# Reordering the up-projection sets so early-started and plain sets alternate, with weight preparation, operand sums and the mean-square work moved in time and between engines

A Trainium2 kernel in Tile, reviewed for correctness before it was run.

## The reference

~~~python
import math
import jax, jax.numpy as jnp
from jax import lax
import numpy as np
D_MODEL = 1024
BATCH = 1
SEQ = 1024
DEPTH = 1
DEC_BATCH = 1
DEC_SEQ = 32
PAST_LEN = 256
CHUNK = 64
N_HEADS = 8
HEAD_DIM = 64
SB_WIDTH = N_HEADS * HEAD_DIM
CONV_WIDTH = 512
CONV_K = 3
PLE_DIM = 256
D_FF = 4 * D_MODEL
Q_BLOCK = 128
EPS = 1e-6
SPLITS = tuple(int(s) for s in np.cumsum([SB_WIDTH, SB_WIDTH, SB_WIDTH, CONV_WIDTH, CONV_WIDTH, CONV_WIDTH, D_MODEL]))
N_PROJ = 3 * SB_WIDTH + 3 * CONV_WIDTH + 2 * D_MODEL
kernel_name = "stick_breaking_shortconv_griffin_step"
def rmsnorm(x, g):
    xf = x.astype(jnp.float32)
    y = xf * lax.rsqrt(jnp.mean(xf * xf, axis=-1, keepdims=True) + EPS)
    return y.astype(x.dtype) * g
def stick_breaking(q, k, v, q_pos, k_pos):
    scale = 1.0 / math.sqrt(HEAD_DIM)
    z = jnp.einsum('bqhd,bkhd->bhqk', q.astype(jnp.float32), k.astype(jnp.float32)) * scale
    mask = k_pos[None, :] < q_pos[:, None]
    log_1m = jnp.where(mask, jax.nn.log_sigmoid(-z), 0.0)
    tail = lax.cumsum(log_1m, axis=3, reverse=True) - log_1m
    a = jnp.where(mask, jnp.exp(jax.nn.log_sigmoid(z) + tail), 0.0)
    out = jnp.einsum('bhqk,bkhd->bqhd', a, v.astype(jnp.float32))
    return out.astype(v.dtype)
def sb_prompt(q, k, v):
    b, t, h, d = q.shape
    nb = t // Q_BLOCK
    qb = q.reshape(b, nb, Q_BLOCK, h, d).swapaxes(0, 1)
    pos = jnp.arange(t, dtype=jnp.int32).reshape(nb, Q_BLOCK)
    kpos = jnp.arange(t, dtype=jnp.int32)
    out = lax.map(lambda a: stick_breaking(a[0], k, v, a[1], kpos), (qb, pos))
    return out.swapaxes(0, 1).reshape(b, t, h, d)
def causal_conv(u, buf, w):
    t = u.shape[1]
    up = jnp.concatenate([buf, u], axis=1)
    y = sum(w[j] * up[:, j:j + t] for j in range(CONV_K))
    return y, up[:, -(CONV_K - 1):]
def layer(x, p, attend, conv_buf, g_mix, w_in, conv_w, w_attn_out, w_conv_out, w_o,
          g_ffn, w_up, w_down, g_ple, w_ple_gate, w_ple):
    b, t, _ = x.shape
    h = rmsnorm(x, g_mix)
    proj = h @ w_in
    q, k, v, cb, cc, cx, ga, gc = jnp.split(proj, SPLITS, axis=-1)
    q = q.reshape(b, t, N_HEADS, HEAD_DIM)
    k = k.reshape(b, t, N_HEADS, HEAD_DIM)
    v = v.reshape(b, t, N_HEADS, HEAD_DIM)
    y_attn = attend(q, k, v).reshape(b, t, SB_WIDTH) @ w_attn_out
    conv_out, new_buf = causal_conv(cc * cx, conv_buf, conv_w)
    y_conv = (cb * conv_out) @ w_conv_out
    merged = jax.nn.sigmoid(ga) * y_attn + jax.nn.sigmoid(gc) * y_conv
    x = x + merged @ w_o
    f = jnp.square(jax.nn.relu(rmsnorm(x, g_ffn) @ w_up)) @ w_down
    x = x + f
    x = x + jax.nn.sigmoid(rmsnorm(x, g_ple) @ w_ple_gate) * (p @ w_ple)
    return x, k, v, new_buf
def setup_inputs(seed: int = 0) -> dict:
    key = jax.random.key(seed)
    ks = jax.random.split(key, 24)
    f32 = jnp.float32
    n = lambda k, shape, s: jax.random.normal(k, shape, f32) * s
    return {
        "x_prompt": n(ks[0], (BATCH, SEQ, D_MODEL), 1.0),
        "x_sample": n(ks[1], (DEC_BATCH, DEC_SEQ, D_MODEL), 1.0),
        "p_prompt": n(ks[2], (DEPTH, BATCH, SEQ, PLE_DIM), 1.0),
        "p_sample": n(ks[3], (DEPTH, DEC_BATCH, DEC_SEQ, PLE_DIM), 1.0),
        "cache_k": n(ks[4], (DEPTH, DEC_BATCH, PAST_LEN, N_HEADS, HEAD_DIM), 1.0),
        "cache_v": n(ks[5], (DEPTH, DEC_BATCH, PAST_LEN, N_HEADS, HEAD_DIM), 1.0),
        "cache_conv": n(ks[6], (DEPTH, DEC_BATCH, CONV_K - 1, CONV_WIDTH), 1.0),
        "g_mix": 1.0 + n(ks[7], (DEPTH, D_MODEL), 0.02),
        "w_in": n(ks[8], (DEPTH, D_MODEL, N_PROJ), D_MODEL ** -0.5),
        "conv_w": n(ks[9], (DEPTH, CONV_K, CONV_WIDTH), CONV_K ** -0.5),
        "w_attn_out": n(ks[10], (DEPTH, SB_WIDTH, D_MODEL), SB_WIDTH ** -0.5),
        "w_conv_out": n(ks[11], (DEPTH, CONV_WIDTH, D_MODEL), CONV_WIDTH ** -0.5),
        "w_o": n(ks[12], (DEPTH, D_MODEL, D_MODEL), D_MODEL ** -0.5),
        "g_ffn": 1.0 + n(ks[13], (DEPTH, D_MODEL), 0.02),
        "w_up": n(ks[14], (DEPTH, D_MODEL, D_FF), D_MODEL ** -0.5),
        "w_down": n(ks[15], (DEPTH, D_FF, D_MODEL), D_FF ** -0.5),
        "g_ple": 1.0 + n(ks[16], (DEPTH, D_MODEL), 0.02),
        "w_ple_gate": n(ks[17], (DEPTH, D_MODEL, D_MODEL), D_MODEL ** -0.5),
        "w_ple": n(ks[18], (DEPTH, PLE_DIM, D_MODEL), PLE_DIM ** -0.5),
        "g_final": 1.0 + n(ks[19], (D_MODEL,), 0.02),
    }
def reference(x_prompt, x_sample, p_prompt, p_sample, cache_k, cache_v, cache_conv,
              g_mix, w_in, conv_w, w_attn_out, w_conv_out, w_o,
              g_ffn, w_up, w_down, g_ple, w_ple_gate, w_ple, g_final):
    xp, xs = x_prompt, x_sample
    kp_l, vp_l, cp_l, ks_l, vs_l, cs_l = [], [], [], [], [], []
    for i in range(DEPTH):
        w = (g_mix[i], w_in[i], conv_w[i], w_attn_out[i], w_conv_out[i], w_o[i],
             g_ffn[i], w_up[i], w_down[i], g_ple[i], w_ple_gate[i], w_ple[i])
        buf0 = jnp.zeros((xp.shape[0], CONV_K - 1, CONV_WIDTH), xp.dtype)
        xp, kp, vp, cp = layer(xp, p_prompt[i], sb_prompt, buf0, *w)
        ck, cv = cache_k[i], cache_v[i]
        past = ck.shape[1]
        def sb_sample(q, k, v, ck=ck, cv=cv, past=past):
            t = q.shape[1]
            kk = jnp.concatenate([ck, k], axis=1)
            vv = jnp.concatenate([cv, v], axis=1)
            q_pos = past + jnp.arange(t, dtype=jnp.int32)
            k_pos = jnp.arange(past + t, dtype=jnp.int32)
            return stick_breaking(q, kk, vv, q_pos, k_pos)
        xs, ks_, vs_, cs = layer(xs, p_sample[i], sb_sample, cache_conv[i], *w)
        kp_l.append(kp); vp_l.append(vp); cp_l.append(cp)
        ks_l.append(ks_); vs_l.append(vs_); cs_l.append(cs)
    y_prompt = rmsnorm(xp, g_final)
    y_sample = rmsnorm(xs, g_final)
    return (y_prompt, y_sample,
            jnp.stack(kp_l), jnp.stack(vp_l), jnp.stack(cp_l),
            jnp.stack(ks_l), jnp.stack(vs_l), jnp.stack(cs_l))
_drawn_inputs = setup_inputs
def setup_inputs(seed=0):
    import zlib
    import numpy as np
    out = dict(_drawn_inputs(seed))
    spreads = {}
    factors = {'g_ffn': 3.448, 'g_ple': 8.0, 'g_final': 2.839}
    for name, (base, spread) in spreads.items():
        noise = np.random.default_rng([zlib.crc32(name.encode()), seed]).standard_normal(out[name].shape)
        drawn = base * np.exp(spread * noise) if base else spread * noise
        out[name] = __import__('jax').numpy.asarray(drawn.astype(out[name].dtype))
    for name, factor in factors.items():
        out[name] = (out[name] * factor).astype(out[name].dtype)
    return out
~~~

## The kernel before

This version passed the check below.

Parts that the change does not touch are left out, as marked.

~~~python
from contextlib import ExitStack
from functools import partial
import concourse.bass as bass
import concourse.tile as tile
from concourse import mybir
from concourse.masks import make_identity
from concourse._compat import with_exitstack
F32 = mybir.dt.float32
F32R = mybir.dt.float32r
AF = mybir.ActivationFunctionType
ALU = mybir.AluOpType
PSUM = bass.MemoryType.PSUM
P = 128
D = 1024
KD = D // P
SEQ = 1024
DEC = 32
T = SEQ + DEC
TT = T // 3
NTT = 3
PAST = 256
NH = 8
HD = 64
SB = 512
CW = 512
PLE = 256
DFF = 4096
NSET_ = DFF // (2 * P)
EPS = 1e-6
HALVES = ("B11", "B21", "B22", "T1", "T2", "T3", "T4")
NBUF = 34
RB = 4
EB = 4
POOL_Y = (4, 5)
SHB = 4
AT1 = (5, 4, 6, 8, 10, 12)
NEARLY = 4
AT2 = (4, 6, 8, 10, 12, 15)
AT_IN = (4, 8, 10, 12, 14, 18)
READY = (8, 9, 10, 11, 12, 13)
CFILL = 4
ORDER = "LSAFBFG"
START = 2.5
MM = {mybir.EngineType.Activation, mybir.EngineType.PE, mybir.EngineType.DVE, mybir.EngineType.Pool}
@with_exitstack
def tile_step(
    ctx: ExitStack,
    tc: tile.TileContext,
    xf, xr_, pT, ckT, cache_v, vecs,
    w_in, w_attn_out, w_conv_out, w_o, w_up, w_down, w_ple_gate, w_ple,
    y_main, y_last, k_out, v_out, v_sample, conv_out,
):
    nc = tc.nc
    cpool = ctx.enter_context(tc.tile_pool(name="cpool", bufs=1))
    bpool = ctx.enter_context(tc.tile_pool(name="bpool", bufs=NBUF))
    wraw = ctx.enter_context(tc.tile_pool(name="wraw", bufs=RB))
    wsp = ctx.enter_context(tc.tile_pool(name="wsp", bufs=2))
    dpool = ctx.enter_context(tc.tile_pool(name="dpool", bufs=1, space=bass.MemoryType.DRAM))
    def blk(name, dt=F32, shape=None):
        return bpool.tile(shape or [P, T], dt, tag="B", name=name)
    ts = [slice(t * TT, (t + 1) * TT) for t in range(NTT)]
    ident = cpool.tile([P, P], F32, name="ident")
    make_identity(nc, ident)
    ones = cpool.tile([P, P], F32, name="ones")
    nc.vector.memset(ones, 1.0)
    eps_t = cpool.tile([P, 1], F32, name="eps_t")
    nc.vector.memset(eps_t, EPS)
    keep = cpool.tile([P, DEC], F32, name="keep")
    drop = cpool.tile([P, DEC], F32, name="drop")
# ... lines 70 to 76 left out
    vecT = cpool.tile([P, 52], F32, name="vecT")
# ... lines 78 to 81 left out
    def raw_w(w, n, kb, name):
        raw = wraw.tile([P, kb, P], F32, tag="raw", name=f"raw_{name}")
        nc.sync.dma_start(raw, w[n])
        return raw
    def load_w(w, n, kb, name, raw=None):
        if raw is None:
            raw = raw_w(w, n, kb, name)
        hi = wsp.tile([P, kb, P], F32R, tag="whi", name=f"whi_{name}")
        lo = wsp.tile([P, kb, P], F32R, tag="wlo", name=f"wlo_{name}")
# ... lines 91 to 93 left out
    def gemm(ps, w, c0, xh, xl, cols, order=None):
        hi, lo = w
        order = order or range(len(xh))
        for k in order:
            wh, wl = hi[:, k, c0 : c0 + P], lo[:, k, c0 : c0 + P]
# ... lines 99 to 107 left out
    TH = T // 2
    TQ = TH // 2
    halves = [slice(0, TH), slice(TH, T)]
    quarters = [slice(t * TQ, (t + 1) * TQ) for t in range(4)]
    oper = {k: [None] * 4 for k in ("B11", "B12", "B21", "B22", "T1", "T2", "T3", "T4")}
    add, sub = ALU.add, ALU.subtract
    dve, pool = nc.vector.tensor_tensor, nc.gpsimd.tensor_tensor
    raws, ws, side = {}, {}, []
    wpool, pools, turn = [None], [], [0]
    spare_ps = []
    def group(name, n=TT):
# ... lines 119 to 122 left out
        return p_.tile([P, 384], F32, tag="g", name=name)[:, :n]
# ... lines 124 to 132 left out
    def half_w(src, name):
        h = wpool[0].tile([P, 4, P], F32R, tag="sh", name=f"sh{name}", bufs=SHB)
        nc.scalar.copy(h, src)
        l = wpool[0].tile([P, 4, P], F32R, tag="sl", name=f"sl{name}", bufs=SHB)
        dve(l, src, h.bitcast(F32), op=sub)
        return h, l
    def even_odd(w):
        return [tuple(x[:, i::2, :] for x in w) for i in range(2)]
    def fetch_pair(s_, w, n):
        raws[s_] = [raw_w(w, i, KD, f"{s_}_{i - n}") for i in (n, n + 1)]
    def prepare_plain(s_, i):
        w = load_w(None, 0, KD, f"{s_}_{i}", raw=raws[s_][i])
        ws.setdefault(s_, {}).update(zip(("A21", "A22") if i else ("A11", "A12"), even_odd(w)))
    def prepare(s_, at=(6, 8, 10, 12, 14, 18)):
        r1, r2 = raws.pop(s_)
        a11, a12, a21, a22 = r1[:, 0::2, :], r1[:, 1::2, :], r2[:, 0::2, :], r2[:, 1::2, :]
        s2, s3, s4 = (wpool[0].tile([P, 4, P], F32, tag="s", name=f"s{i}_{s_}", bufs=3) for i in (2, 3, 4))
        w = ws[s_] = {}
        def first():
            w.update(zip(("A11", "A12"), even_odd(load_w(None, 0, KD, f"{s_}", raw=r1))))
        def part(k, src):
            w[k] = half_w(src, f"{k}_{s_}")
        steps = {
            0: [partial(pool, s3, a11, a21, op=sub)],
            1: [partial(pool, a21, a21, a22, op=add)],
            2: [partial(pool, s2, a21, a11, op=sub)],
            3: [partial(pool, s4, s2, a12, op=sub)],
        }
        parts = [partial(part, k, x) for k, x in (("S1", a21), ("S2", s2), ("S3", s3), ("S4", s4), ("A22", a22))]
        for n, g in zip(at, [first] + parts):
            if g is not first or s_ not in held_p:
                steps.setdefault(n, []).append(g)
        for n in range(max(at) + 1):
            for f in steps.get(n, ()):
                f()
            yield
    held_p, c11 = {}, {}
    early_raw, early_w = {}, {}
    def early_fetch(s_, w, n):
        early_raw[s_] = raw_w(w, n, KD, f"e{s_}")
    def early_split(s_):
        early_w[s_] = even_odd(load_w(None, 0, KD, f"e{s_}", raw=early_raw.pop(s_)))
    def early_first(s_, t):
# ... lines 176 to 182 left out
    def products(name, terms, c, p_=None, ks=range(4), first=None, last=True):
# ... lines 184 to 187 left out
        for (wh, wl), b in terms:
            for k in ks:
                o, z = oper[b][k], last and n == len(ks) * len(terms) - 1
                on = dict(skip_group_check=not (new and last))
                nc.tensor.matmul(p_, wh[:, k, :], o[:, 0, c], start=new and n == 0, stop=False, **on)
                nc.tensor.matmul(p_, wh[:, k, :], o[:, 1, c], start=False, stop=False, **on)
                nc.tensor.matmul(p_, wl[:, k, :], o[:, 0, c], start=False, stop=z, **on)
                n += 1
        return p_
    def seven(s_, m1, m2, last, after=None):
        after = after or {}
        w = ws.pop(s_)
        u2, s5 = ([wpool[0].tile([P, TQ], F32, tag=k, name=f"{k}_{s_}{t}") for t in range(2)] for k in ("u2", "s5"))
# ... lines 201 to 204 left out
        def done(k):
            after.get(k, int)()
        if s_ in held_p:
            p1 = [held_p[s_][:, quarters[t]] for t in range(2)]
# ... lines 209 to 217 left out
        else:
            p1 = [wpool[0].tile([P, TQ], F32, tag="p1", name=f"p1_{s_}{t}") for t in range(2)]
# ... lines 220 to 231 left out
            for t, a, b in q:
                dve(m1[:, a], product("A12", "B21", t), p1[t], op=add)
                yield
            done("11")
        for t, a, b in q:
            product("S3", "T3", t, x[t])
            if s_ in held_p:
                dve(u2[t], u2[t], p1[t], op=add)
            dve(m2[:, b], x[t], s5[t], op=sub)
            yield
        done("22")
        for t, a, b in q:
            product("S4", "B22", t, z[t])
            dve(m1[:, b], u2[t], z[t], op=sub)
            yield
        done("12")
        for t, a, b in q:
            product("A22", "T4", t, x[t])
            if s_ in held_p:
                dve(m2[:, a], x[t], p1[t], op=add)
                last(m2, a)
            else:
                last(m2, a, x[t])
            yield
            if t == 0:
                done("near")
        held_p.pop(s_, None)
        done("21")
    def after(n, *gens):
        for _ in range(n):
            yield
        for g in gens:
            yield from g
    def call(f, *a):
        f(*a)
        yield
    def run(body):
        for _ in body:
            for g in list(side):
                if next(g, g) is g:
                    side.remove(g)
    goff = (3 * SB + 3 * CW) // P
    coff = 3 * SB // P
    SETS = [("g", 0), ("g", 2)] + [(nm, 0) for nm in ("cc", "cx", "cb", "q", "k", "v")] + [("g", 8)]
# ... lines 276 to 300 left out
    gps = ctx.enter_context(tc.tile_pool(name="gps", bufs=2, space=PSUM))
    tps = ctx.enter_context(tc.tile_pool(name="tps1", bufs=2, space=PSUM))
    c_in = ExitStack()
    wpool[0] = c_in.enter_context(tc.tile_pool(name="ipool", bufs=2))
    ips = c_in.enter_context(tc.tile_pool(name="ips", bufs=4, space=PSUM))
    pools[:] = [ips, gps, ips]
    rs = blk("rs")
    ssq = cpool.tile([P, 9], F32, name="ssq")
    rst = cpool.tile([P, 9], F32, name="rst")
# ... lines 310 to 317 left out
    def sums_x():
# ... lines 319 to 325 left out
        def t2(j):
            mix(x[j]["x11"], x[j]["x11"], g[j][0], x[j]["x22"], add)
        def t4(j):
            mix(x[j]["x21"], x[j]["x21"], g[j][1], x[j]["x11"], sub)
# ... lines 330 to 332 left out
        def each(f, js=range(4)):
            for j in js:
                f(j)
        near, far = (0, 1), (2, 3)
        each(scaled_t3, near)
        yield
        each(scaled_t3, far)
        each(t1)
        yield
        for k in ("T1", "T3"):
            parts(k, near)
            yield
            parts(k, far)
# ... lines 346 to 348 left out
        yield
        parts("T2", near)
        each(t4, near)
        yield
        parts("T2", far)
# ... lines 354 to 356 left out
        yield
        parts("T4", near)
        yield
        parts("T4", far)
    def spread(r9, dst, q0):
        w = min(3 * P, T - q0 * P)
        pr = tps.tile([P, 512], F32, tag="tp", name="pr")
        for i in range(q0, q0 + 3):
            n = P if i < 8 else DEC
            dg = cpool.tile([P, P], F32, tag="dg", name="dg", bufs=3)
# ... lines 367 to 387 left out
    gd = dpool.tile([16, P, T], F32, name="gd")
    NSET = DFF // (2 * P)
    NCH = 2
    NP_ = NSET // NCH
    md_ = {(k, c): dpool.tile([NP_, P, T // 2], F32, name=f"md{k}{c}") for k in HALVES for c in range(NCH)}
    def md(k, s_):
        return md_[k, s_ // NP_][s_ % NP_]
    xd = dpool.tile([KD, P, T], F32, name="xd")
    xe = dpool.tile([KD, P, T], F32, name="xe")
    td = [dpool.tile([KD // 2, P, T // 2], F32, name=f"td{k}") for k in range(4)]
    qd = dpool.tile([4, P, 2, SEQ], F32, name="qd")
    kd = dpool.tile([4, 2, P, SEQ], F32, name="kd")
    vd = dpool.tile([4, 2, P, 8 * P], F32, name="vd")
    cvd = dpool.tile([4, 2, P, T], F32, name="cvd")
    ed = dpool.tile([KD, P, T], F32, name="ed")
# ... lines 403 to 405 left out
    qsT, ksT, vsT = ([cpool.tile(sh, F32, name=f"{nm}s{p}") for p in range(4)] for nm, sh in (("q", [P, DEC]), ("k", [P, DEC]), ("v", [P, P])))
    for p_ in range(4):
        nc.gpsimd.memset(vsT[p_], 0.0)
    vlast = cpool.tile([64, 4, 2, 4], F32, name="vlast")
    def feed(units):
        got = {}
        def fetch(upto):
            for i in range(len(units)):
                if i <= upto and i not in got:
                    got[i] = units[i][0]()
        fetch(1)
        w = units[0][1](got[0])
        yield
        for i, (_, _, body, (at, ahead), then) in enumerate(units):
            it, n, last = body(w), 0, i + 1 == len(units)
            while True:
                if n == at:
                    fetch(i + ahead)
                if n == then and not last:
                    w = units[i + 1][1](got[i + 1])
                size = next(it, it)
                if size is it:
                    break
                n += 1
                yield size
    def scaled(m, by=None):
        if by is None:
            dve(m, m, rs, op=ALU.mult)
        else:
            nc.vector.scalar_tensor_tensor(m, m, by, rs, op0=ALU.mult, op1=ALU.mult)
    def keys_or_queries(nm, p, m):
        scaled(m, HD**-0.5 if nm == "q" else None)
# ... lines 438 to 453 left out
    def values(p, m):
# ... lines 455 to 464 left out
        pt = tps.tile([P, 4, P], F32, tag="tp", name=f"pts_v{p}")
# ... lines 466 to 470 left out
        for q0 in (0, 4):
            pt = tps.tile([P, 4, P], F32, tag="tp", name=f"pt_v{p}_{q0}")
# ... lines 473 to 481 left out
    def conv_in(nb, m):
# ... lines 483 to 490 left out
        e = cpool.tile([P, 4], F32, tag="ce", name=f"ce{nb}", bufs=2)
        s = cpool.tile([P, 2], F32, tag="cs", name=f"cs{nb}", bufs=2)
# ... lines 493 to 525 left out
    def follow(nm, n, ms, wait=0):
        gens = []
        for p, m in zip((n, n + 1), ms):
# ... lines 529 to 535 left out
            else:
                gens.append({"cx": conv_in, "cb": conv_gate, "g": gate_done}[nm](p, m))
        side.extend([after(wait, gens[0]), after(wait + {"v": 6, "cx": 8, "cb": 7, "g": 3}.get(nm, 1), gens[1])])
    def first_gates():
        m, late = [blk(f"sg{n}") for n in range(2)], []
# ... lines 541 to 656 left out
    def embed_fetch(g):
        raw = ew[g] = wraw.tile([P, 8, P], F32, tag="raw", name=f"raw_pw{g}")
# ... lines 659 to 683 left out
    def queries(p, j, c):
        q = live["q", p, j, c] = apool.tile([P, 2, 256], F32R, tag="Q", name=f"q{p}{j}{c}", bufs=3)
# ... lines 686 to 689 left out
    def scores(p, j, i):
        q, kk = live["q", p, j, i // 2], st["k", p, j]
        L = P * (i + 1)
        nh = 1 if L <= 512 else 2
        W = L // nh
        z = zps.tile([P, 2, 512], F32, tag="z", name=f"z{p}{j}{i}")
# ... lines 696 to 702 left out
        r = apool.tile([P, SEQ], F32, tag="R", name=f"r{p}{j}{i}", bufs=4)
# ... lines 704 to 719 left out
    def turned(shape, name):
        late_ps.append(late_ps.pop(0))
        return late_ps[-1].tile(shape, F32, tag="tp", name=name)
    def flip(p, j, i):
# ... lines 724 to 726 left out
        if u == 0:
            live["A"] = [[None, None], [None, None]]
            for s_ in range(2):
# ... lines 730 to 732 left out
                for hl in range(2):
                    if nblk == 4:
                        a = blk(f"at{nm}{hl}{s_}", F32R, [P, 4, 256])
                    else:
                        a = apool.tile([P, 2, 256], F32R, tag="A2", name=f"at{nm}{hl}{s_}", bufs=2)
                    live["A"][hl][s_] = a
        A = live["A"]
# ... lines 740 to 756 left out
    def gather(p, j, c):
        A = live.pop(("A", p, j, c))
# ... lines 759 to 771 left out
        lo = tpool.tile([64, 256], F32, tag="avl", name=f"avl{p}{j}{c}", bufs=2)
# ... lines 773 to 794 left out
    def branch_high(b):
        nm, n = b
        hi = wsp.tile([P, 4, P], F32R, tag="whi", name=f"whi_o{nm}{n}")
        nc.scalar.copy(hi, fetched[b][0])
        made[b] = hi
    def branch_low(b):
        nm, n = b
        lo = wsp.tile([P, 4, P], F32R, tag="wlo", name=f"wlo_o{nm}{n}")
# ... lines 803 to 878 left out
    SEQ_B = [("c", CFILL)]
# ... lines 880 to 929 left out
    LK = PAST + DEC
# ... lines 931 to 952 left out
    def fill(upto):
        nonlocal done
        while done < upto - 0.12 and turn_n[0] < len(plan):
            hooks_to(turn_n[0])
            size, f = plan[turn_n[0]]
# ... lines 958 to 965 left out
    with tc.manual_schedule(engines=MM):
        nc.scalar.preload_act_table_set("sqrt_and_others")
        run(first_gates())
        for s_ in range(2, len(SETS)):
            nm, n = SETS[s_]
            if s_ == 2:
                side.append(after(1, stats_x()))
            elif s_ == 4:
                nc.scalar.preload_act_table_set("sigmoid_and_others")
            if s_ + 1 < len(SETS):
                side.append(prepare(f"i{s_ + 1}", AT_IN))
            else:
                side.extend([after(4, second_parts(0)), after(6, second_parts(1)), after(4, call(hooks_to, -20)), after(10, call(hooks_to, 0))])
            if s_ + 2 < len(SETS):
                side.append(after(5, call(fetch_in, s_ + 2)))
            m = blk(f"m1_i{s_}"), blk(f"m2_i{s_}")
            run(seven(f"i{s_}", *m, copy_of))
            if s_ + 1 < len(SETS):
                follow(nm, n, m, 6 * (s_ == 2))
# ... lines 985 to 988 left out
        run(ahead(START))
        while side:
            run(range(1))
    c_in.close()
    c_att = ExitStack()
    tpool = c_att.enter_context(tc.tile_pool(name="tpool", bufs=2))
    zps = c_att.enter_context(tc.tile_pool(name="zps", bufs=1, space=PSUM))
    aps = c_att.enter_context(tc.tile_pool(name="aps", bufs=2, space=PSUM))
    late_ps = [tps, aps]
    apool = c_att.enter_context(tc.tile_pool(name="apool", bufs=2))
    pools[:] = [gps]
    osT = tpool.tile([P, 4, DEC], F32, tag="os", name="osT", bufs=1)
    def samples():
# ... lines 1002 to 1019 left out
        for j in range(2):
            pt = turned([P, 4, P], f"pas{j}")
            for a, (s0, n) in enumerate(((0, P), (P, P), (PAST, DEC))):
                nc.tensor.transpose(pt[:n, a, :], s[:, j, s0 : s0 + n], ident)
            at = blk(f"ats{j}", F32, [P, 3, P])
            nc.gpsimd.memset(at[:, 2, :], 0.0)
            nc.scalar.copy(at[:, 0:2, :], pt[:, 0:2, :])
            nc.scalar.copy(at[:DEC, 2, :], pt[:DEC, 2, :])
            ats.append(at)
            yield
        for j in range(2):
# ... lines 1031 to 1040 left out
    SAMPLE_AT = {4: 1, 8: 1, 9: 1, 10: 1, 11: 1, 12: 1, 14: 1}
    nf = ORDER.count("F")
    LAST = len(steps)
    def blocks_at(n):
        return steps[n][2] + 1 if 0 <= n < LAST else 0
    splits = {}
    for p in range(3):
        for i in range(4):
            splits.setdefault(LAST - 21 + 4 * p + i, []).append((p, slice(264 * i, 264 * i + 264)))
    def spare(n):
        scan, turn, held, new = blocks_at(n - 1), blocks_at(n - 2), blocks_at(n - 3), blocks_at(n)
        u = 0.28 * scan + 0.13 * (scan > 0) + 0.17 * turn + 0.12 * (turn > 0)
        u -= 0.114 * new + 0.109 * turn
        if held and held % 2 == 0:
            u += 0.42 - 0.238 * held
        u += 0.42 * len(splits.get(n - 1, ()))
        return u / 2.93
    def shares():
# ... lines 1059 to 1078 left out
    with tc.manual_schedule(engines=MM):
        queries(0, 0, 0)
        queries(0, 0, 1)
        for i, m in enumerate(last_m[1]):
            nc.sync.dma_start(gd[last_m[0] + i], m)
        for n in range(LAST + 3):
# ... lines 1085 to 1089 left out
            if n < LAST:
                i = steps[n][2]
                if i % 2 == 0 and n + 4 < LAST:
                    p_, j_, i_ = steps[n + 4]
                    queries(p_, j_, i_ // 2)
                if i == 2 and n + 8 < LAST:
                    keys_values(*steps[n + 8][:2])
            for op in ORDER:
                if op == "S" and n < LAST:
                    scores(*steps[n])
                    if n == LAST - 1:
                        zf = zps.tile([P, 2, 512], F32, tag="z", name="zf")
                        spare_ps.extend(zf[:, h, :] for h in range(2))
                elif op == "L":
# ... lines 1104 to 1108 left out
                    split_low.clear()
                elif op == "F" and n < LAST + 2:
                    done_f += 1
                    fill(share[n] + (share[n + 1] - share[n]) * done_f / nf)
                    if done_f == 1 and n in SAMPLE_AT:
                        next(sample, None)
                elif op == "G" and n >= 3 and steps[n - 3][2] % 2 == 1:
                    p, j, i_ = steps[n - 3]
                    gather(p, j, i_ // 2)
                elif op in "AB" and 2 <= n <= LAST + 1:
                    if op == "A":
                        parts = flip(*steps[n - 2])
                    next(parts, None)
            for p, c in splits.get(n, ()):
                split_high(p, c)
            branches_ahead(n)
# ... lines 1125 to 1133 left out
    gps2 = ctx.enter_context(tc.tile_pool(name="gps2", bufs=4, space=PSUM))
    c_mlp = ExitStack()
    fpool = wpool[0] = c_mlp.enter_context(tc.tile_pool(name="fpool", bufs=2))
    pools[:] = [gps, gps2, gps2]
    turn[0] = 0
    def row_rms(src, r9, blocks, name, square=False):
        ps = tps.tile([P, 512], F32, tag="tp", name=f"ps_{name}")
# ... lines 1141 to 1144 left out
        for m, a, b in ((P, b0, b1), (DEC, 8, blocks[-1] + 1)):
            if a >= b:
                continue
            if square:
                nc.vector.tensor_scalar(r9[:m, a:b], ps[:m, a:b], 1.0 / D, EPS, op0=ALU.mult, op1=ALU.add)
            else:
                nc.scalar.activation(r9[:m, a:b], ps[:m, a:b], AF.Sqrt, bias=eps_t[:m], scale=1.0 / D)
        nc.vector.reciprocal(r9[:, b0 : blocks[-1] + 1], r9[:, b0 : blocks[-1] + 1])
    def inv_rms(src, r, name, square=False):
        r9 = cpool.tile([P, 9], F32, name=f"r9{name}")
# ... lines 1155 to 1169 left out
    def sums(j, e, o):
# ... lines 1171 to 1175 left out
        mix(t1, x11, ge, x12, ALU.subtract)
        mix(t2, x22, go, t1, ALU.add)
        mix(x22, x22, go, x12, ALU.subtract)
        mix(x21, x21, go, t2, ALU.subtract)
        return {"T1": t1, "T2": t2, "T3": x22, "T4": x21}
    raw_t = [None] * (KD // 2)
    def fetch_t(j, pair):
        t_ = blk(f"rt{j}{pair}", F32, [P, 2, TH])
        for i in range(2):
            nc.sync.dma_start(t_[:, i, :], td[2 * pair + i][j])
        raw_t[j] = raw_t[j] or {}
        raw_t[j].update({f"T{2 * pair + i + 1}": t_[:, i, :] for i in range(2)})
    def part_raw(k, j):
        part_t(k, j, raw_t[j][k])
    def fetch_up(s_):
        fetch_pair(f"u{s_}", w_up, 2 * s_)
    def early_up(s_):
# ... lines 1193 to 1198 left out
    def wo_high(n):
        hi = wsp.tile([P, KD, P], F32R, tag="whi", name=f"whi_wo{n}")
        nc.scalar.copy(hi, wo[n])
        wo[n] = wo[n], hi
    def wo_low(n):
        raw, hi = wo[n]
        lo = wsp.tile([P, KD, P], F32R, tag="wlo", name=f"wlo_wo{n}")
# ... lines 1206 to 1215 left out
    def wo_post(n, t):
        dve(xs[n][:, ts[t]], wo.pop((n, t)), xs[n][:, ts[t]], op=add)
    def wo_after(n):
        x1.append(xs[n])
# ... lines 1220 to 1223 left out
        if n:
            (dve if n == KD - 1 else pool)(ssq1, ssq1, q, op=add)
    def wo_sums(n):
        if n % 2 and n < KD - 1:
            for k, src in sums(n // 2, x1[n - 1], x1[n]).items():
                nc.sync.dma_start(td["T1 T2 T3 T4".split().index(k)][n // 2], src)
    def output_projection():
        for n in range(KD):
# ... lines 1232 to 1237 left out
            else:
                early_split("u0")
            if n == 0:
                branch_post(("a", KD - 1), 2)
# ... lines 1242 to 1251 left out
            wo_group(n, 0, range(KD))
            if n > 1:
                wo_post(n - 1, 2)
            if n + 1 < KD:
                wo_low(n + 1)
            wo_after(n - 1)
            wo_group(n, 1, range(KD))
            wo_post(n, 0)
            wo_sums(n - 1)
            wo_group(n, 2, range(KD))
            wo_post(n, 1)
        wo_post(KD - 1, 2)
        wo_after(KD - 1)
    def mean_squares():
        nonlocal rs2
        rs2 = blk("rs2")
        for c in ts:
            ps = tps.tile([P, 512], F32, tag="tp", name=f"ps_ms{c.start}")[:, :TT]
            nc.tensor.matmul(ps, ones, ssq1[:, c], start=True, stop=True)
            nc.vector.tensor_scalar(rs2[:, c], ps, 1.0 / D, EPS, op0=ALU.mult, op1=ALU.add)
            yield
            yield
        for i in range(0, T, 132):
            nc.vector.reciprocal(rs2[:, i : i + 132], rs2[:, i : i + 132])
            yield
    bh, bl = [None] * KD, [None] * KD
    def relu2(m, c, src=None):
        nc.scalar.activation(m[:, c], m[:, c] if src is None else src, AF.Relu)
    def square(m, c):
        nc.scalar.square(m[:, c], m[:, c])
    def mid_sums(s_, m1, m2):
        a, b = halves
        ta, tb = blk(f"ta{s_}", F32, [P, 2, TH]), blk(f"tb{s_}", F32, [P, 2, TH])
        dve(ta[:, 0, :], m1[:, a], m1[:, b], op=sub)
        nc.sync.dma_start(md("T1", s_), ta[:, 0, :])
        dve(m1[:, b], m2[:, b], m1[:, b], op=sub)
        nc.sync.dma_start(md("T3", s_), m1[:, b])
        dve(ta[:, 1, :], m1[:, b], m1[:, a], op=add)
        nc.sync.dma_start(md("T2", s_), ta[:, 1, :])
        yield
        dve(tb[:, 0, :], m2[:, a], ta[:, 1, :], op=sub)
        nc.sync.dma_start(md("T4", s_), tb[:, 0, :])
    def up_early():
        order = [("P", 0), ("P", 1), ("C", 0), ("C", 1), ("P", 2), ("C", 2), ("P", 3), ("C", 3)]
        splits = {("P", 0): 1, ("C", 1): 2, ("P", 2): 3}
        for k, i in order:
            s_ = f"u{i}"
            if k == "P":
                if i % 2 == 0:
                    pair, out = (blk(f"{c}{i}", F32, [P, 2, TH]) for c in ("pe", "ce"))
                held_p[s_], c11[i] = pair[:, i % 2, :], out[:, i % 2, :]
            for t in range(2):
                if k == "P":
                    early_first(s_, t)
                else:
                    p_ = early_second(s_, t)
                    relu2(c11[i], quarters[t], p_)
                if t == 0 and (k, i) in splits:
                    early_split(f"u{splits[k, i]}")
                yield
            if k == "C":
                nc.scalar.square(c11[i], c11[i])
                nc.sync.dma_start(md("B11", i), c11.pop(i))
    def up_set(s_):
        m1, m2 = blk(f"m1_{s_}"), blk(f"m2_{s_}")
        if s_ < NEARLY:
            nc.sync.dma_start(m1[:, halves[0]], md("B11", s_))
        sums_ = mid_sums(s_, m1, m2)
        def done(m, i, c, key):
            square(m, halves[c])
            nc.sync.dma_start(md(key, s_), m[:, halves[c]])
        def c11():
            relu2(m1, halves[0])
            done(m1, 0, 0, "B11")
        def c22():
            relu2(m2, halves[1])
            done(m2, 1, 1, "B22")
        def c12():
            relu2(m1, halves[1])
            square(m1, halves[1])
        def c21():
            done(m2, 1, 0, "B21")
            next(sums_, None)
        return seven(f"u{s_}", m1, m2, relu2, {"11": c11, "22": c22, "12": c12, "near": partial(next, sums_), "21": c21})
    SEVEN = (
        ("P1", "A11", "B11"), ("P2", "A12", "B21"), ("P5", "S1", "T1"), ("P6", "S2", "T2"),
        ("P7", "S3", "T3"), ("P4", "A22", "T4"), ("P3", "S4", "B22"),
    )
    ND = NCH * 7 * 4
    dws, opd, mraw, sw, dt_ = {}, {}, {}, {}, {}
    def unit(u):
        c, r = divmod(u, 28)
        i, n2 = divmod(r, 4)
        return c, i, n2
    def quarter_w(to, a, b, c, n2):
        n = 2 * n2 + a
        nc.sync.dma_start(to, w_down[n, b][:, c * NP_ : (c + 1) * NP_, :])
    def fetch_w(u):
        c, i, n2 = unit(u)
        k = SEVEN[i][0]
        raw = dws[u] = wraw.tile([P, NP_, P], F32, tag="raw", name=f"raw_dn{u}")
        a, b = {"P2": (0, 1), "P5": (1, 1), "P4": (1, 1), "P3": (0, 1)}.get(k, (0, 0))
        quarter_w(raw, a, b, c, n2)
        if k == "P5":
            sw[n2] = swp.tile([P, T], F32, tag="sw", name=f"sw{u}")
            quarter_w(sw[n2][:, : NP_ * P].rearrange("p (k n) -> p k n", n=P), 1, 0, c, n2)
        elif k == "P7":
            dws[u] = raw, wraw.tile([P, NP_, P], F32, tag="raw", name=f"raw_dn{u}b")
            quarter_w(dws[u][1], 1, 0, c, n2)
    def sum_w(u):
# ... lines 1362 to 1371 left out
        else:
            dve(s, s, raw, op=add if k == "P5" else sub)
            dws[u] = s
    def high_w(u):
        hi = wsp.tile([P, NP_, P], F32R, tag="whi", name=f"whi_dn{u}")
        nc.scalar.copy(hi, dws[u])
        dws[u] = dws[u], hi
    def low_w(u):
        raw, hi = dws[u]
        lo = wsp.tile([P, NP_, P], F32R, tag="wlo", name=f"wlo_dn{u}")
# ... lines 1382 to 1409 left out
    def fetch_x(c, n, h):
        if c < NCH - 1:
            e = dp.tile([P, TH], F32, tag="e", name=f"e{c}{n}{h}", bufs=EB)
# ... lines 1413 to 1418 left out
    def into_x(c, n, h, src, e):
        (dve if c == NCH - 1 else pool)(src, src, rs2[:, halves[h]], op=ALU.mult)
        def whole():
            dve(e, e, src, op=add)
            if c < NCH - 1:
                nc.sync.dma_start(xe[n][:, halves[h]], e)
            else:
                q = dp.tile([P, TH], F32, tag="q", name=f"q{n}{h}", bufs=2)
# ... lines 1427 to 1430 left out
    def squares(n, h, q):
        if not seen:
            seen["ssq2"] = blk("ssq2")
        s2 = seen["ssq2"][:, halves[h]]
        if h in seen:
            dve(s2, s2, q, op=add)
        else:
            nc.vector.tensor_copy(s2, q)
        seen[h] = True
    def norm_late(n, c):
# ... lines 1441 to 1446 left out
    def down_unit(u):
# ... lines 1448 to 1451 left out
        e = None
        ends = {"P2": (0, 0), "P7": (1, 1), "P4": (1, 0), "P3": (0, 1)}.get(k)
        if ends:
            n, h = 2 * n2 + ends[0], ends[1]
            e = fetch_x(c, n, h)
        if k in ("P1", "P5", "P6"):
            d = state({"P1": "b1", "P5": "b5", "P6": "b6"}[k], n2)
        elif k in ("P2", "P7"):
            d = dp.tile([P, TH], F32, tag="e", name=f"c{u}", bufs=EB)
        else:
            d = held({"P4": "b6", "P3": "b5"}[k], n2)
        for t in range(2):
# ... lines 1464 to 1472 left out
            elif k in ("P2", "P6"):
                dve(d[:, q], ps, held("b1", n2)[:, q], op=add)
            elif k == "P7":
                b6 = held("b6", n2)[:, q]
                dve(d[:, q], ps, held("b5", n2)[:, q], op=add)
                dve(b6, ps, b6, op=add)
            elif k == "P4":
                dve(d[:, q], ps, d[:, q], op=add)
            else:
                dve(d[:, q], d[:, q], ps, op=sub)
            yield
        if k == "P6":
            b5 = held("b5", n2)
            later.append(partial(dve, b5, d, b5, op=sub))
        if ends:
            into_x(c, n, h, d, e)
    tt = [slice(0, 384), slice(384, 768), slice(768, T)]
    PASSES = ((0, 1, 2, 3, 4, 5, 6, 7), (6, 7, 0, 1, 2, 3, 4, 5), (4, 5, 1, 2, 3, 0, 6, 7))
    todo = [(t, n) for t, ns in enumerate(PASSES) for n in ns]
    KEPT = {(1, 1), (1, 2), (1, 3), (2, 7)}
    SPLITS = [(0, n) for n in range(KD)] + [(1, n) for n in range(6)] + [(2, 0), (2, 6), (2, 7)]
    rf = cpool.tile([P, 9], F32, name="rf")
    nc.vector.memset(rf, 1.0)
    r9 = cpool.tile([P, 9], F32, name="r9n2")
    nc.vector.memset(r9, 1.0)
    praws, pws, ems, pgs = {}, {}, {}, {}
    LW = T - 2 * 3 * P
    lr = tt[2]
    LB = LW // 3
# ... lines 1502 to 1504 left out
    def ple_high(i):
# ... lines 1506 to 1509 left out
        else:
            hi = wsp.tile([P, KD, P], F32R, tag="whi", name=f"whi_pg{i}")
            lo = wsp.tile([P, KD, P], F32R, tag="wlo", name=f"wlo_pg{i}")
# ... lines 1513 to 1517 left out
    def embedding(u):
        if u < len(todo):
            t, n = todo[u]
            e = ems[u] = swp.tile([P, T], F32, tag="sw", name=f"em{u}")
# ... lines 1522 to 1526 left out
    def tile_g(name, t):
        return lpool.tile([P, 384], F32, tag="g", bufs=5, name=name)[:, : tt[t].stop - tt[t].start]
# ... lines 1529 to 1534 left out
    def post_b(u):
        t, n = todo[u]
        g, xx = gs.pop(u), x1[n][:, tt[t]]
        dve(g, ems.pop(u)[:, tt[t]], g, op=ALU.mult)
        pool(xx, xx, g, op=add)
    def post_c(u, by=pool):
        t, n = todo[u]
        xx, ssq = x1[n][:, tt[t]], seen["ssq3"][:, tt[t]]
        if n == PASSES[t][0]:
            nc.scalar.square(ssq, xx)
        else:
            q = tile_g(f"pq{u}", t)
            nc.scalar.square(q, xx)
            by(ssq, ssq, q, op=add)
    def put_y(n, t):
        xx, g = x1[n][:, tt[t]], gfin[:, n : n + 1]
        nc.vector.scalar_tensor_tensor(xx, xx, g, seen["rsf"][:, tt[t]], op0=ALU.mult, op1=ALU.mult)
        nc.sync.dma_start(y_main[n][:, tt[t]], xx)
    def diagonals(r9, q0):
        dgs = []
        for i in range(q0, q0 + 3):
            dg = cpool.tile([P, P], F32, tag="dg", name="dg", bufs=3)
# ... lines 1557 to 1559 left out
    def everywhere(dst, q0):
        w = min(3 * P, T - q0 * P)
        pr = tps.tile([P, 512], F32, tag="tp", name="pr")
# ... lines 1563 to 1566 left out
    def rows_into(ps, src, first, last):
        for i in range(3):
            nc.tensor.matmul(
                ps[:LB, i : i + 1], src[:, i * LB : (i + 1) * LB], ones[:, 0:1], start=first and i == 0, stop=last and i == 2,
                skip_group_check=True,
            )
    def last_rows(ps):
        rl = cpool.tile([P, 3], F32, name="rl")
        nc.scalar.activation(rl[:LB, :], ps[:LB, 0:3], AF.Sqrt, bias=eps_t[:LB], scale=1.0 / D)
        nc.vector.reciprocal(rl[:LB, :], rl[:LB, :])
        pr = tps.tile([P, 512], F32, tag="tp", name="prl")[:, :LW]
        for i in range(3):
            dg = cpool.tile([P, P], F32, tag="dg", name="dgl", bufs=3)
# ... lines 1580 to 1585 left out
    def busy(n):
        ps = tps.tile([P, 512], F32, tag="tp", name="ps_busy")
        for _ in range(n):
            nc.tensor.matmul(ps[:, :P], ones, ones, start=True, stop=True)
    def finish(u):
# ... lines 1591 to 1598 left out
        dve(g_, ems.pop(u)[:, lr], g_, op=ALU.mult)
        dve(xx, xx, g_, op=add)
        q = tile_g("ql", 2)
        dve(q, xx, xx, op=ALU.mult)
        ps = tps.tile([P, 512], F32, tag="tp", name="ps_last")
# ... lines 1604 to 1614 left out
        for n0, bs in ((0, (1, 2, 3)), (4, POOL_Y), (3, (0, 6, 7))):
            tiles[n0] = y = blk(f"yl{n0}", F32, [P, 3, LW])
            for j, i in enumerate(bs):
                o, xi = y[:, j, :], x1[i][:, lr]
                if i in POOL_Y:
                    pool(o, xi, rsf, op=ALU.mult)
                elif i < KD - 1:
                    dve(o, xi, pr, op=ALU.mult)
# ... lines 1623 to 1649 left out
    POSTS = {3: (0,), 4: (1, 2), 5: (3, 4), 6: (5,)}
    CLOSE = {4: (0,), 5: (1, 2), 6: (3, 4), 7: (5,)}
# ... lines 1652 to 1654 left out
    with tc.manual_schedule(engines=MM):
        def all_t():
            o, e = x1[-1], x1[-2]
            raw_t[KD // 2 - 1] = sums(KD // 2 - 1, e, o)
            yield
            for i, k in enumerate(("T1", "T2", "T3", "T4")):
                for j in (3, 0, 1, 2):
                    part_raw(k, j)
                    if i == 1 and j < 3:
                        fetch_t(j, 1)
                    yield
        for j in range(KD // 2 - 1):
            fetch_t(j, 0)
        early_up(2)
        early_up(3)
        side += [all_t(), after(1, call(fetch_up, 0)), after(3, prepare("u0", AT1)), after(7, call(fetch_up, 1))]
        run(up_early())
        x1.clear()
        side.append(after(14, mean_squares()))
        for s_ in range(NSET):
            if s_ + 1 < NSET:
                side.append(prepare(f"u{s_ + 1}", AT2) if s_ + 1 < NEARLY else prepare(f"u{s_ + 1}"))
            if s_ + 2 < NSET:
                side.append(after(5, call(fetch_up, s_ + 2)))
            if s_ == NSET - 1:
                side.append(after(1, call(fetch_w, 0), call(fetch_mids, 0, 4), call(fetch_w, 1)))
                side.extend(after(5 + 2 * v, call(high_mid, v), call(low_mid, v)) for v in range(4))
                side.append(after(8, call(fetch_mids, 4, 6), call(high_w, 0), call(low_w, 0), call(fetch_w, 2)))
            run(up_set(s_))
        while side:
            run(range(1))
        c_mlp.close()
        swp = ctx.enter_context(tc.tile_pool(name="swp", bufs=4))
        c_down = ExitStack()
        dp = c_down.enter_context(tc.tile_pool(name="dp", bufs=1))
        x1 += [None] * KD
        LASTP = ND - 4
        for u in range(ND):
# ... lines 1693 to 1718 left out
            settle(1 + (u >= LASTP) + (u >= LASTP + 2))
            next(body)
            if v < ND:
                low_mid(v)
# ... lines 1723 to 1740 left out
        lpool = ctx.enter_context(tc.tile_pool(name="lpool", bufs=2))
# ... lines 1742 to 1769 left out
def kernel(**inputs):
# ... lines 1771 to 1807 left out
    for name, v in data.items():
        v = arrays[f"in_{name}_dram"] = _np.ascontiguousarray(v)
        args[name] = nc.dram_tensor(
            f"in_{name}_dram", v.shape, _mybir.dt.from_np(v.dtype), kind="ExternalInput"
        ).ap()
    for name, shape in outs.items():
        args[name] = nc.dram_tensor(f"out_{name}_dram", shape, F32, kind="ExternalOutput").ap()
# ... lines 1815 to 1830 left out
~~~

## The change

The four up-projection sets whose first products are computed early are short, so their weight preparation and output sums crowd together when they run back to back. The change interleaves them with full-length sets (4, 0, 5, 1, 6, 2, 7, 3, then 8 to 15). It prepares the short sets' weight sums on the Vector engine instead of GpSimd, and defers their operand sums into the following set. The early weight splits move earlier, and the mean-square reduction moves past the last short set.

~~~diff
--- before.py
+++ after.py
@@ -32,11 +32,10 @@
 RB = 4
 EB = 4
 POOL_Y = (4, 5)
 SHB = 4
-AT1 = (5, 4, 6, 8, 10, 12)
+AT1 = (3, 5, 7, 9, 11, 12)
 NEARLY = 4
-AT2 = (4, 6, 8, 10, 12, 15)
 AT_IN = (4, 8, 10, 12, 14, 18)
 READY = (8, 9, 10, 11, 12, 13)
 CFILL = 4
 ORDER = "LSAFBFG"
@@ -142,22 +141,23 @@
         raws[s_] = [raw_w(w, i, KD, f"{s_}_{i - n}") for i in (n, n + 1)]
     def prepare_plain(s_, i):
         w = load_w(None, 0, KD, f"{s_}_{i}", raw=raws[s_][i])
         ws.setdefault(s_, {}).update(zip(("A21", "A22") if i else ("A11", "A12"), even_odd(w)))
-    def prepare(s_, at=(6, 8, 10, 12, 14, 18)):
+    def prepare(s_, at=(6, 8, 10, 12, 14, 18), by=None):
         r1, r2 = raws.pop(s_)
         a11, a12, a21, a22 = r1[:, 0::2, :], r1[:, 1::2, :], r2[:, 0::2, :], r2[:, 1::2, :]
+        by = by or pool
         s2, s3, s4 = (wpool[0].tile([P, 4, P], F32, tag="s", name=f"s{i}_{s_}", bufs=3) for i in (2, 3, 4))
         w = ws[s_] = {}
         def first():
             w.update(zip(("A11", "A12"), even_odd(load_w(None, 0, KD, f"{s_}", raw=r1))))
         def part(k, src):
             w[k] = half_w(src, f"{k}_{s_}")
         steps = {
-            0: [partial(pool, s3, a11, a21, op=sub)],
-            1: [partial(pool, a21, a21, a22, op=add)],
-            2: [partial(pool, s2, a21, a11, op=sub)],
-            3: [partial(pool, s4, s2, a12, op=sub)],
+            0: [partial(by, s3, a11, a21, op=sub)],
+            1: [partial(by, a21, a21, a22, op=add)],
+            2: [partial(by, s2, a21, a11, op=sub)],
+            3: [partial(by, s4, s2, a12, op=sub)],
         }
         parts = [partial(part, k, x) for k, x in (("S1", a21), ("S2", s2), ("S3", s3), ("S4", s4), ("A22", a22))]
         for n, g in zip(at, [first] + parts):
             if g is not first or s_ not in held_p:
@@ -1260,8 +1260,9 @@
             wo_sums(n - 1)
             wo_group(n, 2, range(KD))
             wo_post(n, 1)
         wo_post(KD - 1, 2)
+        early_split("u1")
         wo_after(KD - 1)
     def mean_squares():
         nonlocal rs2
         rs2 = blk("rs2")
@@ -1292,9 +1293,9 @@
         dve(tb[:, 0, :], m2[:, a], ta[:, 1, :], op=sub)
         nc.sync.dma_start(md("T4", s_), tb[:, 0, :])
     def up_early():
         order = [("P", 0), ("P", 1), ("C", 0), ("C", 1), ("P", 2), ("C", 2), ("P", 3), ("C", 3)]
-        splits = {("P", 0): 1, ("C", 1): 2, ("P", 2): 3}
+        splits = {("C", 0): 2, ("C", 1): 3}
         for k, i in order:
             s_ = f"u{i}"
             if k == "P":
                 if i % 2 == 0:
@@ -1305,9 +1306,9 @@
                     early_first(s_, t)
                 else:
                     p_ = early_second(s_, t)
                     relu2(c11[i], quarters[t], p_)
-                if t == 0 and (k, i) in splits:
+                if t == 1 and (k, i) in splits:
                     early_split(f"u{splits[k, i]}")
                 yield
             if k == "C":
                 nc.scalar.square(c11[i], c11[i])
@@ -1330,10 +1331,16 @@
             relu2(m1, halves[1])
             square(m1, halves[1])
         def c21():
             done(m2, 1, 0, "B21")
-            next(sums_, None)
-        return seven(f"u{s_}", m1, m2, relu2, {"11": c11, "22": c22, "12": c12, "near": partial(next, sums_), "21": c21})
+            if s_ < NEARLY:
+                side.append(after(2, sums_))
+            else:
+                next(sums_, None)
+        ends = {"11": c11, "22": c22, "12": c12, "21": c21}
+        if s_ >= NEARLY:
+            ends["near"] = partial(next, sums_)
+        return seven(f"u{s_}", m1, m2, relu2, ends)
     SEVEN = (
         ("P1", "A11", "B11"), ("P2", "A12", "B21"), ("P5", "S1", "T1"), ("P6", "S2", "T2"),
         ("P7", "S3", "T3"), ("P4", "A22", "T4"), ("P3", "S4", "B22"),
     )
@@ -1666,17 +1673,18 @@
         for j in range(KD // 2 - 1):
             fetch_t(j, 0)
         early_up(2)
         early_up(3)
-        side += [all_t(), after(1, call(fetch_up, 0)), after(3, prepare("u0", AT1)), after(7, call(fetch_up, 1))]
+        seq = [4, 0, 5, 1, 6, 2, 7, 3] + list(range(8, NSET))
+        side += [all_t(), after(1, call(fetch_up, seq[0])), after(3, prepare(f"u{seq[0]}", AT1, dve)), after(7, call(fetch_up, seq[1]))]
         run(up_early())
         x1.clear()
-        side.append(after(14, mean_squares()))
-        for s_ in range(NSET):
-            if s_ + 1 < NSET:
-                side.append(prepare(f"u{s_ + 1}", AT2) if s_ + 1 < NEARLY else prepare(f"u{s_ + 1}"))
-            if s_ + 2 < NSET:
-                side.append(after(5, call(fetch_up, s_ + 2)))
+        side.append(after(110, mean_squares()))
+        for i_, s_ in enumerate(seq):
+            if i_ + 1 < NSET:
+                side.append(prepare(f"u{seq[i_ + 1]}", by=dve if seq[i_ + 1] < NEARLY else None))
+            if i_ + 2 < NSET:
+                side.append(after(5, call(fetch_up, seq[i_ + 2])))
             if s_ == NSET - 1:
                 side.append(after(1, call(fetch_w, 0), call(fetch_mids, 0, 4), call(fetch_w, 1)))
                 side.extend(after(5 + 2 * v, call(high_mid, v), call(low_mid, v)) for v in range(4))
                 side.append(after(8, call(fetch_mids, 4, 6), call(high_w, 0), call(low_w, 0), call(fetch_w, 2)))
~~~

## The check

The check is the build for the chip, then a run in the instruction-level simulator with its race detector on. The run must end, and the outputs must be finite and agree with the reference within bounds. The ways it can end:

A. it passes
B. a data race: two accesses to the same memory (SBUF, PSUM or DRAM) that nothing orders, a PSUM bank conflict among them
C. a semaphore race: a wait that different increments can meet, or an increment or clear that is not ordered with a wait and can change what the wait sees
D. deadlock or hang: instructions wait on each other for ever, whether the build finds the cycle, the simulator stops, or the run times out
E. NaN or inf turns up in an output or on the way
F. wrong values: finite, but they differ from the reference by more than the check allows
G. a read of memory that was never written or still holds another tile's data, or an access out of bounds
H. the build refuses the kernel: no space, an operand or instruction that the hardware rules do not allow, or a check of the builder such as low-precision accumulation
I. the chip stops the program with an error

## The review, before the run

The code runs under `tc.manual_schedule(engines=MM)`, which covers ACT, PE, DVE and Pool, so each of these engines keeps the written order. Tile orders the data accesses. The risk is therefore a slot wait whose release depends on work written later on the same engine.

**Iteration counts.** A plain set in `seven` yields 14 times (A11, S1, S2, A12, S3, S4, A22, two quarters each). A held set yields 10. Some of those lines are hidden, but `after(110, ...)` fits: four pairs of 24 plus one 14 give 110, the start of set u9.

**Early weights (`whi`/`wlo`, 2 slots).**
- u0 and u1 fill both slots, and u2 takes u0's slot after C0.
- `prepare("u4", AT1, dve)` now runs `first` at up_early iteration 6 and takes u1's slot after C1.
- u3's split, written at iteration 7, must wait for C2 at iteration 11.
- ACT and DVE stall there, but PE needs at most four more PSUM groups (P2 and C2) and six slots rotate. This is a stall without a cycle.

**Half weights (`sh`/`sl`, 4 slots).** u4's A22 copy waits for its S1 or S2 products, within six PSUM groups, so PE can reach them. For u5 and u1 the fifth half always finds an earlier one consumed. Every key is in `w` before its product is written: u5's S2 arrives at iteration 0 and is needed at 2 or later.

**B blocks (34).** There are 28 operands, two `pe` blocks and `ssq1`, which makes 31. m1, m2 and ta fill the rest, and tb waits for m1's stores. At iteration 110 the `pe` blocks are gone, so `rs2` fits, well before the down phase reads it.

**Deferred sums.** `side.append(after(2, sums_))` runs at iterations 2 and 3 of the next set, before that set's first m1 write at 6. A missing `near` key falls back to `int`.

**Raw weights (4 slots).** A fetch may wait for the previous pair's A22 split. Only the DMA side waits.

**Weight sums (tag `"s"`, `bufs=3`).** Each `prepare` writes s3, s2 and s4 at steps 0, 2 and 3. It frees s2, s3 and s4 at steps 10, 12 and 14, when `half_w` has read them. The second read in `half_w` is `dve(l, src, h.bitcast(F32), op=sub)`, on DVE.

- `prepare(u5)` starts at iteration 0 of run u0, which has 10 iterations. In run u5 its step 10 falls at iteration 0, step 12 at iteration 2 and step 14 at iteration 4.
- `prepare(u1, by=dve)` starts at iteration 0 of run u5. It writes s3 at iteration 0, into the slot of u5's s2.
- It writes s2 at iteration 2, into the slot of u5's s3.
- It writes s4 at iteration 3. The three slots then hold u1's s3, u1's s2 and u5's s4, so none is free.
- u5's s4 is released only after the DVE subtraction written at iteration 4. DVE is stopped on u1's s4 write from iteration 3, which comes first in its order.

That is a cycle on one engine. Strictly rotating slots would bring it sooner, at iteration 0.

The old code was safe twice over. These sums ran on Pool, which could wait while DVE went on. `AT2` also put a held set's S4 at step 12, iteration 2 of the next run. The DVE preparation of u0 is safe because `AT1` finishes all of u4's halves inside `up_early`. u1 is the first to meet the cycle; u2 and u3 repeat the pattern.

Numerics are unchanged: the same subtractions run on another engine, and sets write separate `md` entries, so their order does not matter. The race detector has little to find, since Tile derives the waits.

**Least trust:** `by=dve if seq[i_ + 1] < NEARLY` together with the default `at` after a 10-iteration set. What could rescue it is a scheduler that moves DVE work despite the manual order, or more yields in the hidden held path.

A 11%, B 1%, C 1%, D 80%, E 1%, F 2%, G 1%, H 3%, I 0%

Forecast: D.

## The result

The version deadlocked.

~~~text
DeadlockException: Deadlock detected!
Tile whi_eu3_9592 (needed by I-9594, InstTensorCopy from kernel.py::90) is waiting for a slot of tag 'whi' of pool 'wsp' (bufs=2); all of that tag's slots are held by whi_eu2_9545, whi_u4_9575.
Tile raw_u5_0_9869 (needed by I-9870, InstDMACopy from kernel.py::83) is waiting for a slot of tag 'raw' of pool 'wraw' (bufs=4); all of that tag's slots are held by raw_eu3_9432, raw_u0_0_9602, raw_u0_1_9604, raw_u4_1_9475.
If the tiles on a line above must be live at the same time, raise bufs= for their tag or give some of them another tag.
  line 1823, in kernel: with _tile.TileContext(nc) as tc:
~~~

## The repair

A later version passed the same check. Against the failing version:

~~~diff
--- before.py
+++ after.py
@@ -27,19 +27,20 @@
 DFF = 4096
 NSET_ = DFF // (2 * P)
 EPS = 1e-6
 HALVES = ("B11", "B21", "B22", "T1", "T2", "T3", "T4")
 NBUF = 34
 RB = 4
 EB = 4
 POOL_Y = (4, 5)
 SHB = 4
-AT1 = (3, 5, 7, 9, 11, 12)
+AT1 = (10, 4, 6, 8, 12, 18)
+AT2 = (0, 4, 6, 8, 10, 13)
 NEARLY = 4
 AT_IN = (4, 8, 10, 12, 14, 18)
 READY = (8, 9, 10, 11, 12, 13)
 CFILL = 4
 ORDER = "LSAFBFG"
 START = 2.5
 MM = {mybir.EngineType.Activation, mybir.EngineType.PE, mybir.EngineType.DVE, mybir.EngineType.Pool}
 @with_exitstack
 def tile_step(
@@ -386,18 +387,19 @@
         for q0 in (0, 3, 6):
             spread(rst, rs, q0)
     gd = dpool.tile([16, P, T], F32, name="gd")
     NSET = DFF // (2 * P)
     NCH = 2
     NP_ = NSET // NCH
     md_ = {(k, c): dpool.tile([NP_, P, T // 2], F32, name=f"md{k}{c}") for k in HALVES for c in range(NCH)}
     def md(k, s_):
         return md_[k, s_ // NP_][s_ % NP_]
+    sqd = dpool.tile([P, T], F32, name="sqd")
     xd = dpool.tile([KD, P, T], F32, name="xd")
     xe = dpool.tile([KD, P, T], F32, name="xe")
     td = [dpool.tile([KD // 2, P, T // 2], F32, name=f"td{k}") for k in range(4)]
     qd = dpool.tile([4, P, 2, SEQ], F32, name="qd")
     kd = dpool.tile([4, 2, P, SEQ], F32, name="kd")
     vd = dpool.tile([4, 2, P, 8 * P], F32, name="vd")
     cvd = dpool.tile([4, 2, P, T], F32, name="cvd")
     ed = dpool.tile([KD, P, T], F32, name="ed")
     oT = []
@@ -1259,22 +1261,26 @@
             wo_post(n, 0)
             wo_sums(n - 1)
             wo_group(n, 2, range(KD))
             wo_post(n, 1)
         wo_post(KD - 1, 2)
         early_split("u1")
         wo_after(KD - 1)
     def mean_squares():
         nonlocal rs2
+        ss = blk("ssb")
+        nc.sync.dma_start(ss, sqd)
+        for _ in range(8):
+            yield
         rs2 = blk("rs2")
         for c in ts:
             ps = tps.tile([P, 512], F32, tag="tp", name=f"ps_ms{c.start}")[:, :TT]
-            nc.tensor.matmul(ps, ones, ssq1[:, c], start=True, stop=True)
+            nc.tensor.matmul(ps, ones, ss[:, c], start=True, stop=True)
             nc.vector.tensor_scalar(rs2[:, c], ps, 1.0 / D, EPS, op0=ALU.mult, op1=ALU.add)
             yield
             yield
         for i in range(0, T, 132):
             nc.vector.reciprocal(rs2[:, i : i + 132], rs2[:, i : i + 132])
             yield
     bh, bl = [None] * KD, [None] * KD
     def relu2(m, c, src=None):
         nc.scalar.activation(m[:, c], m[:, c] if src is None else src, AF.Relu)
@@ -1327,19 +1333,20 @@
         def c22():
             relu2(m2, halves[1])
             done(m2, 1, 1, "B22")
         def c12():
             relu2(m1, halves[1])
             square(m1, halves[1])
         def c21():
             done(m2, 1, 0, "B21")
             if s_ < NEARLY:
-                side.append(after(2, sums_))
+                next(sums_)
+                side.append(after(1, sums_))
             else:
                 next(sums_, None)
         ends = {"11": c11, "22": c22, "12": c12, "21": c21}
         if s_ >= NEARLY:
             ends["near"] = partial(next, sums_)
         return seven(f"u{s_}", m1, m2, relu2, ends)
     SEVEN = (
         ("P1", "A11", "B11"), ("P2", "A12", "B21"), ("P5", "S1", "T1"), ("P6", "S2", "T2"),
         ("P7", "S3", "T3"), ("P4", "A22", "T4"), ("P3", "S4", "B22"),
@@ -1672,22 +1679,24 @@
                     yield
         for j in range(KD // 2 - 1):
             fetch_t(j, 0)
         early_up(2)
         early_up(3)
         seq = [4, 0, 5, 1, 6, 2, 7, 3] + list(range(8, NSET))
         side += [all_t(), after(1, call(fetch_up, seq[0])), after(3, prepare(f"u{seq[0]}", AT1, dve)), after(7, call(fetch_up, seq[1]))]
         run(up_early())
         x1.clear()
-        side.append(after(110, mean_squares()))
+        nc.sync.dma_start(sqd, ssq1)
+        side.append(after(120, mean_squares()))
         for i_, s_ in enumerate(seq):
             if i_ + 1 < NSET:
-                side.append(prepare(f"u{seq[i_ + 1]}", by=dve if seq[i_ + 1] < NEARLY else None))
+                nx = f"u{seq[i_ + 1]}"
+                side.append(after(6, prepare(nx, AT2, dve)) if seq[i_ + 1] < NEARLY else prepare(nx))
             if i_ + 2 < NSET:
                 side.append(after(5, call(fetch_up, seq[i_ + 2])))
             if s_ == NSET - 1:
                 side.append(after(1, call(fetch_w, 0), call(fetch_mids, 0, 4), call(fetch_w, 1)))
                 side.extend(after(5 + 2 * v, call(high_mid, v), call(low_mid, v)) for v in range(4))
                 side.append(after(8, call(fetch_mids, 4, 6), call(high_w, 0), call(low_w, 0), call(fetch_w, 2)))
             run(up_set(s_))
         while side:
             run(range(1))
~~~

## Which parts matter

Each of these was run through the same check:

- only the part of the repair at lines 36 to 36 (from `AT1 = (3, 5, 7, 9, 11, 12)`) of the failing version: deadlocked ("DeadlockException: Deadlock detected! / Tile raw_u6_1_10313 (needed by I-10314, InstDMACopy from kernel.py::84) is waiting for a slot of tag 'raw' of pool 'wraw' (bufs=4); all of that tag's slots are held by raw_u1_0_10119, raw_u1_1_10121, raw_u5_1_9871, raw_u6_0_10311. / Tile s4_u1_10220 (needed by I-10280, InstTensorTensor from kernel.py::168) is waiting for a slot of tag 's' of pool 'fpool' (bufs=3); all of that tag's slots are held by s2_u1_10218, s3_u1_10219, s4_u5_10038.")
- only the part of the repair at lines 395 to 395 (from `xd = dpool.tile([KD, P, T], F32, name="xd")`) of the failing version: deadlocked, as before
- only the part of the repair at lines 1336 to 1336 (from `side.append(after(2, sums_))`) of the failing version: deadlocked, as before
- the repair without its part at lines 1271 to 1271 (from `nc.tensor.matmul(ps, ones, ssq1[:, c], start=True, stop=True)`) of the failing version: passed the check
- the repair without its part at lines 1336 to 1336 (from `side.append(after(2, sums_))`) of the failing version: passed the check
- the repair without its part at lines 1681 to 1684 (from `side.append(after(110, mean_squares()))`) of the failing version: deadlocked ("DeadlockException: Deadlock detected! / Tile raw_u6_1_10314 (needed by I-10315, InstDMACopy from kernel.py::84) is waiting for a slot of tag 'raw' of pool 'wraw' (bufs=4); all of that tag's slots are held by raw_u1_0_10120, raw_u1_1_10122, raw_u5_1_9872, raw_u6_0_10312. / Tile s4_u1_10229 (needed by I-10281, InstTensorTensor from kernel.py::168) is waiting for a slot of tag 's' of pool 'fpool' (bufs=3); all of that tag's slots are held by s2_u1_10227, s3_u1_10228, s4_u5_10039.")

## Why

**What the message says.** Tag `whi` has two slots. The stuck instruction is the high copy of `early_split("u3")`. The holders are `whi_eu2` and `whi_u4`, and both are written earlier in the code.

**Counting iterations of `run(up_early())`.** The body runs first, then the side generators. Each pair takes two iterations, so C0 is 4 and 5, C1 is 6 and 7, P2 is 8 and 9, and C2 is 10 and 11.

- `splits = {("C", 0): 2, ("C", 1): 3}` with `t == 1` puts the u2 split at iteration 5 and the u3 split at iteration 7.
- `after(3, prepare(..., AT1, dve))` runs its step n at iteration 3 + n. `AT1[0]` is 3, so u4's `first` comes at iteration 6.

The requests therefore run eu0, eu1, eu2 (5), u4 (6), eu3 (7). eu2 takes eu0's slot once C0 is done, and u4 takes eu1's once C1 is done. For eu3 there remain eu2's slot, last read by C2 at 10 and 11, and u4's slot, last read in `up_set(4)` after `up_early`. Both releases are written after the request.

The old order had no third claimant. It prepared u0 here, and `if g is not first or s_ not in held_p` skips `first` for a held set. Putting u4, which is not held, at the head of `seq` with `AT1[0]` at 3 made `first` run between the two early splits; the old value 5 would have put it at iteration 8, after both.

**The second line of the message.** The u5 fetch is written later, during u4's run. One of its holders, `raw_eu3`, is freed only by the stuck split. This is a consequence.

**A second fault behind the first.** With only `AT1` repaired, the tool stops on `s4_u1`, held by `s2_u1`, `s3_u1` and `s4_u5`. `prepare(u1, by=dve)` writes its s4 at iteration 3 of u5's run. u5's S4 split is step 14 of its own preparation. With ten iterations in u0's run (a count that rests partly on omitted lines) it falls at iteration 4. Its low half is a DVE subtraction, written behind the DVE write that waits for the slot.

**What cures it.**

- `AT1 = (10, 4, 6, 8, 12, 18)` moves u4's `first` to iteration 13. eu3 can then take eu1's slot after C1, and u4 can take eu2's after C2. The part run shows that this removes the first deadlock but is not enough.
- `after(6, prepare(nx, AT2, dve))` moves u1's sums to iterations 6 to 9 of u5's run, after u5's S4 split. The repair without the part that holds this line stops on `s4_u1` again.

Neither hides the fault: in both places the request now follows a release in code order, neither tag was given more slots, and no check was relaxed.

**What has nothing to do with it.** The repair passes without the change from `ssq1` to `ss` in the matmul, and without the change in `c21`. The `sqd` tile alone changes nothing. The `sqd` store and `after(120, ...)` sit in the same part as the second cure and were not run apart from it. The two curing lines, with the `AT2` constant, are the smallest repair that the evidence suggests (not run as a pair).

**Not settled.** No PSUM tile is listed as waiting, and P2 and C2 make four calls in all to the early functions, which fits six slots if each call takes one group. What kept PE from finishing C2 lies in lines that are left out, among them the bodies of `early_first` and `early_second`. The message shows that eu2's slot was not released, but not why.

## On a chip

The build stops while placing tiles, so no program reaches a chip. If the same order were forced into instructions, the engines would wait on each other: the Trainium skill's page "Debugging Trainium Hangs" gives an unsatisfiable set of dependencies or semaphore waits as a cause of hangs. That outcome was not run.

## The review in hindsight

The letter was right, and the cycle the review named is real: the run with only `AT1` repaired reports `s4_u1` waiting on `s2_u1`, `s3_u1` and `s4_u5`, the three holders the review listed. It was not the first failure, though.

The review found the first one and dismissed it. It wrote that "u3's split, written at iteration 7, must wait for C2 at iteration 11" and closed with "This is a stall without a cycle." That rested on PE being free to run P2 and C2 ahead because "six slots rotate". It took PSUM slots to be the only thing PE could wait for, while the bodies of the two early functions are left out.

The visible code gave enough reason to keep the doubt open: neither holder's release is written before the request. The sentence naming "Least trust" should have listed `AT1` and `splits` too. The claim that `AT1` makes u0's preparation safe was made for tag `"s"`, where no run contradicts it; it does not cover `whi`.

## What to carry to other kernels

When work is reordered under a fixed per-engine order, list for each tag the first writes and last uses (reads or writes) in code order, and check that every request finds a slot whose last use is already written. Treat a request whose only releases come later in the code as a deadlock until the whole chain is shown to be free; here a wait judged a mere stall stopped the build. Check every tag again after one is cleared: repairing the `whi` order alone only exposed the `"s"` order behind it. Moving a slot-taking operation to an engine that must also free that tag's slots, as from Pool to DVE here, can close a cycle.
